# A change to a kernel

A Trainium2 kernel in Tile. Each change is traced through the code before it is run; then its result is given, and at the end why.

## The inputs

From the reference program:

~~~python
D_MODEL = 1024
BATCH = 1
SEQ = 256
DEPTH = 2
GRID_W = 64
CTX_LEN = 256
CHUNK = 64
CONV_K = 7
EPS = 1e-6
F32 = jnp.float32
M_HEADS = 16
M_HEAD_DIM = 64
M_INNER = M_HEADS * M_HEAD_DIM
M_GROUPS = 2
M_STATE = 128
M_CONV_DIM = M_INNER + 2 * M_GROUPS * M_STATE
M_IN = M_INNER + M_CONV_DIM + 2 * M_HEADS
R_HEADS = 16
R_HEAD_DIM = 64
R_W = R_HEADS * R_HEAD_DIM
R_DECAY_LORA = 64
R_AAA_LORA = 64
R_GATE_LORA = 160
R_IN = 3 * R_W + 2 * R_DECAY_LORA + 2 * R_AAA_LORA + R_GATE_LORA
R_GN_EPS = 64e-5
G_HEADS = 8
G_HEAD_DIM = 128
G_W = G_HEADS * G_HEAD_DIM
G_IN = 4 * G_W + 4 * G_HEADS
R_OFF = M_IN
G_OFF = R_OFF + R_IN
GATE_OFF = G_OFF + G_IN
N_IN = GATE_OFF + 3 * D_MODEL
D_FF = 4 * D_MODEL
kernel_name = 'hybrid_ssd_rwkv7_gdn_prefix_dit'
_first_inputs = setup_inputs
_narrow_inputs = setup_inputs
~~~

The reference program's inputs, by name, type and shape:

~~~text
x: float32 [1, 256, 1024]
c: float32 [1, 1024]
ctx: float32 [1, 256, 1024]
c_ctx: float32 [1024]
ada_w: float32 [2, 1024, 6144]
ada_b: float32 [2, 6144]
norm1_g: float32 [2, 1024]
norm2_g: float32 [2, 1024]
final_g: float32 [1024]
w_in: float32 [2, 1024, 13280]
m_conv_w: float32 [2, 7, 1536]
m_conv_b: float32 [2, 1536]
m_a_log: float32 [2, 2, 16]
m_dt_bias: float32 [2, 2, 16]
m_d: float32 [2, 16]
m_norm_g: float32 [2, 1024]
r_mu: float32 [2, 3488]
r_w0: float32 [2, 2, 1024]
r_w2: float32 [2, 2, 64, 1024]
r_a0: float32 [2, 2, 1024]
r_a2: float32 [2, 2, 64, 1024]
r_g2: float32 [2, 160, 1024]
r_k_k: float32 [2, 1024]
r_k_a: float32 [2, 1024]
r_r_k: float32 [2, 16, 64]
r_ln_g: float32 [2, 1024]
r_ln_b: float32 [2, 1024]
g_conv_w: float32 [2, 7, 3072]
g_a_log: float32 [2, 2, 8]
g_dt_bias: float32 [2, 2, 8]
g_norm_g: float32 [2, 128]
w_bm: float32 [2, 1024, 1024]
w_br: float32 [2, 1024, 1024]
w_bg: float32 [2, 1024, 1024]
w_out: float32 [2, 1024, 1024]
w_ff1: float32 [2, 1024, 4096]
w_ff2: float32 [2, 4096, 1024]
~~~

## The kernel

This version passes the check below. Parts that the changes do not touch are left out, as marked.

~~~python
import math
from contextlib import ExitStack
import concourse.bass as bass
import concourse.tile as tile
from concourse import mybir
from concourse.masks import make_identity
F32 = mybir.dt.float32
F32R = mybir.dt.float32r
AF = mybir.ActivationFunctionType
ALU = mybir.AluOpType
AX = mybir.AxisListType
D = 1024
T = 512
NL = 2
# ... lines 15 to 20 left out
    return bass.AP(tensor=base.tensor, offset=base.offset + off, ap=[list(base.ap[0])] + [list(d) for d in dims])
def weave(*parts):
    live = [[g, n, 0] for g, n in parts]
    while live:
        p = min(live, key=lambda e: (e[2] + 0.5) / e[1])
        p[2] += 1
        try:
            next(p[0])
        except StopIteration:
            live.remove(p)
            continue
        yield
# ... lines 33 to 49 stand in the diff
        return (eng or self.nc.vector).tensor_tensor(out=out, in0=a, in1=b, op=op)
    def ts(self, out, a, s1, op0=ALU.mult, s2=None, op1=None, eng=None):
        e = eng or self.nc.vector
        if op1 is None:
            return e.tensor_scalar(out=out, in0=a, scalar1=s1, scalar2=None, op0=op0)
        return e.tensor_scalar(out=out, in0=a, scalar1=s1, scalar2=s2, op0=op0, op1=op1)
    def stt(self, out, a, s, b, op0=ALU.mult, op1=ALU.mult):
        return self.nc.vector.scalar_tensor_tensor(out=out, in0=a, scalar=s, in1=b, op0=op0, op1=op1)
    def mm(self, out, lhsT, rhs, start=True, stop=True, **kw):
        return self.nc.tensor.matmul(out, lhsT, rhs, start=start, stop=stop, **kw)
    def tr(self, out, in_):
        p = in_.shape[0]
        return self.nc.tensor.transpose(out, in_, self.ident[:p, :p])
    def dma(self, out, in_):
        return self.nc.sync.dma_start(out=out, in_=in_)
    def load(self, out, in_):
        return self.nc.sync.dma_start(out=out, in_=in_)
    def gen(self, shape=None, name="gen"):
        return self.ps.tile(shape or [128, 512], F32, tag="gen", name=name)
    def ggen(self, shape, name):
        return self.sp.tile(shape, F32, tag="ggen", name=name, bufs=1)
    def mmt(self, name="mm"):
        return self.mp.tile([128, T], F32, tag="mm", name=name)
# ... lines 73 to 77 left out
        self.tt(out, in_, e, ALU.pow, eng=self.nc.gpsimd)
    def consts(self, sp):
        nc, cp = self.nc, self.cp
# ... lines 81 to 85 left out
        gp = nc.gpsimd
# ... lines 87 to 100 left out
        for h in range(2):
            p = slice(64 * h, 64 * h + 64)
            sel(self.gmask[p, 0, :], 1, -1, ALU.is_ge)
# ... lines 104 to 109 stand in the diff
        self.bones = cp.tile([128, 128], F32, name="bones")
        nc.vector.memset(self.bones, 0.0)
        nc.vector.memset(self.bones[0:64, 0:64], 1.0)
        nc.vector.memset(self.bones[64:128, 64:128], 1.0)
        yi = sp.tile([128, 8, 32], F32, name="yinit")
# ... lines 115 to 124 left out
        I = self.ins
        for li in range(NL):
# ... lines 127 to 129 left out
        ps = self.gen([128, 128], "bps")
# ... lines 131 to 136 left out
    def wblock(self, src, n=128, eng=None):
        w = []
        kk = self.wk
        for k in range(0, 8, kk):
            raw = self.wp.tile([128, kk, n], F32, tag="wraw", name="wraw", bufs=self.raw_bufs)
            self.dma(raw, src[128 * k : 128 * (k + kk)].rearrange("(k p) n -> p k n", p=128))
            hi, lo = self.split(self.wp, raw, [128, kk, n], "w", eng or self.nc.gpsimd)
            w += [(hi[:, i], lo[:, i]) for i in range(kk)]
        return w
    def split(self, pool, raw, shape, tag, eng=None):
        hi = pool.tile(shape, F32R, tag=tag + "hi", name=tag + "hi")
        lo = pool.tile(shape, F32R, tag=tag + "lo", name=tag + "lo")
        self.nc.scalar.copy(hi, raw)
        self.tt(lo, raw, hi.bitcast(F32), ALU.subtract, eng=eng)
        return hi, lo
    def gemm(self, ps, w, a, t0=0, t1=T, m=128):
# ... lines 153 to 158 left out
    def proj(self, li, col, m=128, t0=0, eng=None):
        w = self.wblock(self.ins["w_in"][li][:, col : col + m], m, eng)
        ps = self.mmt("pj")
        self.gemm(ps[0:m, t0:], w, self.h, t0, T, m)
        return ps
    def cond(self, p):
# ... lines 165 to 169 left out
        self.dma(rows[8:16], self.ins["c_ctx"].rearrange("(k p) -> k p", p=128))
        raw = self.gen([128, 16], "craw")
        self.tr(raw, rows)
        t = p.tile([128, 16], F32, name="ctan")
        self.act(t, raw, AF.Tanh, scale=0.5)
        self.stt(t, t, 1.0, raw, ALU.add, ALU.mult)
# ... lines 176 to 198 stand in the diff
            self.tt(self.modT[:, li, 4 * b : 4 * b + 4, :], v, self.bcol[:, o : o + 4].unsqueeze(2).to_broadcast([128, 4, 2]), ALU.add)
            yield
    def token_rms(self, x, pool, t0, n=1.0 / D):
        nc = self.nc
        acc = self.gen(name="nacc")
        for k in range(8):
            sq = pool.tile([128, T], F32, tag="nsq", name="nsq", bufs=3)
# ... lines 206 to 210 left out
        pt = self.gen(name="npt")
        j0 = t0 // 128
# ... lines 213 to 224 left out
    def norm_h(self, li, which, x, pool, t0=0, perm=False, rb=None):
        nc = self.nc
        mt = self.modT[:, li].rearrange("p (s k) m -> p s m k", k=8)
        A = pool.tile([128, 2, 8], F32, tag="nA", name="nA")
        self.stt(A, mt[:, 3 * which + 1], 1.0, self.gain(li, which).unsqueeze(1).to_broadcast([128, 2, 8]), ALU.add, ALU.mult)
        B = mt[:, 3 * which]
        hhi = self.hp.tile([128, 8, T], F32R, tag="hhi", name="hhi")
        hlo = self.hp.tile([128, 8, T], F32R, tag="hlo", name="hlo")
        if rb is None:
            rb = self.token_rms(x, pool, t0)
        for k in range(8):
            t = pool.tile([128, T], F32, tag="nt", name="nt", bufs=3)
            for m, a in ((1, 0), (0, 256)):
                if a < t0:
                    continue
                sl = slice(a, a + 256)
                self.stt(t[:, sl], x[:, k, sl], A[:, m, k : k + 1], rb[:, sl], ALU.mult, ALU.mult)
                src, hi, lo = t[:, sl], hhi[:, k, sl], hlo[:, k, sl]
                if perm and m == 0:
                    src = src.rearrange("p (r c) -> p c r", r=4)
                    hi = hi.rearrange("p (c r) -> p c r", r=4)
                    lo = lo.rearrange("p (c r) -> p c r", r=4)
                self.act(hi, src, AF.Identity, bias=B[:, m, k : k + 1])
                self.stt(lo, src, B[:, m, k : k + 1], hi.bitcast(F32), ALU.add, ALU.subtract)
        return hhi, hlo
    def params(self, li, pp):
        nc, I = self.nc, self.ins
        pt = self.lp.tile([128, 4, 128], F32, name="ptab")
# ... lines 253 to 268 left out
        for nm in ("r_k_k", "r_k_a", "r_ln_g", "r_ln_b"):
# ... lines 270 to 278 left out
        ps = self.gen(name="pps")
# ... lines 280 to 286 left out
        for nm in ("w0", "a0", "mconv", "m_conv_b", "gconv0", "gconv1", "g_norm_g"):
# ... lines 288 to 296 left out
        nc, I = self.nc, self.ins
        lp = self.lp
        raw = sp.tile([128, 8, 128], F32, tag="sraw", name="sraw")
# ... lines 300 to 309 left out
        hi, lo = self.split(sp, raw, [128, 8, 128], "sc")
        yield
        ps = self.mmt("sps")
# ... lines 313 to 328 left out
        self.act(e, e, AF.Exp, scale=-1.0)
# ... lines 330 to 375 left out
        for hf in range(2):
# ... lines 377 to 379 left out
        self.ELB = lp.tile([128, 64, 8], F32, name="ELB")
# ... lines 381 to 383 left out
        self.tokB = lp.tile([128, 4, 128], F32, name="tokB")
        for R, tk in ((R1, self.tokA), (R2, self.tokB)):
# ... lines 386 to 390 left out
        self.necs = lp.tile([128, 2, 4, 8], F32, name="necs")
# ... lines 392 to 396 left out
        for R, tk in ((cs[0:64], self.csM), (dt, self.dtM), (el, self.wM)):
# ... lines 398 to 409 left out
    def shift_mix(self, ps, ti, out, m=128, t0=0):
# ... lines 411 to 427 left out
    def rwkv_lora(self, li, gp):
        nc, I = self.nc, self.ins
        f = lambda ap: ap.bitcast(F32)
        a, b = slice(0, 64), slice(64, 128)
        LS = []
# ... lines 433 to 446 left out
        for hp in range(8):
# ... lines 448 to 464 left out
        nc, I = self.nc, self.ins
        t0 = 256 if li == NL - 1 else 0
# ... lines 467 to 523 left out
        nc, I, rp = self.nc, self.ins, self.rp
        last = li == NL - 1
        R = {}
        tiles = lambda tag: [rp.tile([128, 256], F32, tag=tag, name=tag, bufs=3) for _ in range(2)]
        for nm, i in (("k", 1), ("v", 2), ("r", 0)):
# ... lines 529 to 557 left out
    def rwkv_prep(self, li, hp, q):
        nc, rp = self.nc, self.rp
        skip = q == 0 and li == NL - 1
# ... lines 561 to 567 left out
        S = {}
# ... lines 569 to 587 left out
        PI = rp.tile([128, 2, 8, 33], F32, tag="PI", name="PI")
        self.act(PI, PP, AF.Exp, scale=HALF_W)
        self.act(PP, PP, AF.Exp, scale=-HALF_W)
        yield
        PC = rp.tile([128, 2, 8], F32, tag="PC", name="PC", bufs=3)
        nc.gpsimd.tensor_copy(PC, fap(PP, [[8 * 33 - 32, 2], [33, 8]], 32))
        pi = fap(PI, [[8 * 33 - 1, 2], [33, 8], [1, 32]], 1)
        v4 = lambda ap: ap.rearrange("p (c t) -> p c t", t=32).unsqueeze(1).to_broadcast([ap.shape[0], 2, 8, 32])
        W = rp.tile([128, 2, 2, 8, 64], F32, tag="W", name="W", bufs=3)
        S.update(W=W, PC=PC)
        for e in range(2):
            p = slice(64 * e, 64 * e + 64)
            eng = nc.gpsimd if e else None
# ... lines 601 to 607 left out
        q1 = rp.tile([128, 2, 256], F32, tag="t2", name="q1")
        self.stt(q1, ta, 1.0, bd(kkn), ALU.add, ALU.mult)
        q4 = q1.rearrange("p d (c t) -> p d c t", t=32)
        for d in range(2):
            self.stt(KB[:, d, :, 32:64], q4[:, d], -0.5, PI[:, d, :, 1 - d : 33 - d], ALU.mult, ALU.mult)
        yield
        self.ts(ta, ta, self.ka_h[:, hp : hp + 1], ALU.mult, self.ka_1[:, hp : hp + 1], ALU.add)
        kd = ta
        self.tt(kd, ta, bd(k))
# ... lines 617 to 623 stand in the diff
                for e in range(2):
                    p = slice(64 * e, 64 * e + 64)
                    o = slice(64 - 64 * e, 128 - 64 * e)
                    self.mm(pg[o, c, 0:nw], KB[p, d, c], W[p, e, d, c, 0:nw])
            nc.scalar.copy(SL[:, d], pg[:, :, 0:32])
# ... lines 629 to 641 left out
        if not skip:
            bn = rp.tile([128, 256], F32, tag="vt", name="bn")
            self.tt(bn, kd[:, 0], kd[:, 1], ALU.add)
            self.stt(bn, bn, self.pc["r_r_k"][:, hp : hp + 1], r, ALU.mult, ALU.mult)
            pb = self.gen([128, 256], "bon")
            self.mm(pb, self.bones, bn)
            bT = rp.tile([128, 256], F32, tag="bT", name="bT", bufs=2)
# ... lines 649 to 655 stand in the diff
            for i in range(4):
                self.tr(pk[:, i], KS[:, 8 * g + 2 * i : 8 * g + 2 * i + 2].rearrange("p a b -> p (a b)"))
            kt = KT[:, 8 * g : 8 * g + 8].rearrange("p (i u) k -> p i u k", u=2)
            for u in range(2):
                for e in range(2):
                    o = slice(64 - 64 * e, 128 - 64 * e)
# ... lines 662 to 666 left out
    def rwkv_inv(self, S, q, U):
        nc, rp = self.nc, self.rp
# ... lines 669 to 679 left out
        XT = rp.tile([128, 8, 32], F32, tag="XT", name="XT", bufs=2)
# ... lines 681 to 685 left out
    def rwkv_scan(self, li, hp, q, S, Unext):
        nc, rp = self.nc, self.rp
        skip = q == 0 and li == NL - 1
        U, W, KT, XT, PC = S["U"], S["W"], S["KT"], S["XT"], S["PC"]
        sl = slice(256 * q, 256 * q + 256)
        A = [self.sp.tile([128, 512], F32, tag="sc", name=f"rA{d}") for d in range(2)]
        for s in range(8):
            cc = (s, 7 - s)
            for d in range(2):
# ... lines 695 to 699 left out
                Z = rp.tile([128, 64], F32, tag="Z", name="Z", bufs=2)
# ... lines 701 to 753 left out
        py = self.gen([128, 256], "ryT")
# ... lines 755 to 757 left out
        self.act(yT, py, AF.Identity, bias=self.pc["r_ln_b"][:, hp : hp + 1], scale=self.pc["r_ln_g"][:, hp : hp + 1])
        self.tt(yT, yT, S["bT"], ALU.add, eng=nc.gpsimd)
        self.tt(yT, yT, gT, eng=nc.gpsimd)
        self.dma(self.yD[li][1][128 * hp : 128 * hp + 128, sl], yT)
        yield
    def rwkv_chain(self, li):
# ... lines 764 to 771 left out
        for i in range(n + 2):
            parts = []
            if 1 <= i <= n:
                hp, q = units[i - 1]
                inv = self.rwkv_inv(St[i - 1], q, Us[q])
                next(inv)
            if i >= 2:
                hp, q = units[i - 2]
# ... lines 780 to 782 left out
            if i < n:
                hp, q = units[i]
                parts.append((self.rwkv_prep(li, hp, q), self.N_RA))
                if q == 1 and hp < 7:
                    parts.append((self.rwkv_proj(li, hp + 1), self.N_RP))
            yield from weave(*parts)
            if i < n:
                St[i] = self.S1
    def conv(self, ps, w, b, out, pool, t0=0):
# ... lines 792 to 805 stand in the diff
                self.act(pi[:, s0:], xs(6 - i), AF.Identity, bias=b, scale=w(6 - i))
            if i:
                self.tt(pa, pa, pi[:, s0:], ALU.add, eng=nc.gpsimd)
            else:
                pa = pi[:, s0:]
        acc = pa
        for k in range(0, 7 - n_act):
            self.stt(acc, xs(k), w(k), acc, ALU.mult, ALU.add)
        self.act(xs(0), acc, AF.Tanh)
# ... lines 815 to 821 stand in the diff
        ps = self.proj(li, G_OFF + 128 * ti, 128, a)
        self.conv(ps, lambda k: self.gconv_col(k, ti), None, dst, self.gp, a)
        yield
    def gdn_ss(self, x, a, tag, bufs=1):
        gp = self.gp
        ps = self.ggen([128, 4], "gss")
        sq = gp.tile([128, T], F32, tag="gsq", name="gsq")
        self.act(sq[:, a:], x[:, a:], AF.Square)
        for j in range(a // 128, 4):
            self.mm(ps[:, j : j + 1], sq[:, 128 * j : 128 * j + 128], self.ones[:, 0:1])
        se = gp.tile([128, 4], F32, tag=tag, name=tag, bufs=bufs)
        self.ts(se[:, a // 128 :], ps[:, a // 128 :], EPS, ALU.add)
        return se
    N_GA = 24
    def gdn_prep(self, li, h):
# ... lines 837 to 845 stand in the diff
        E2 = gp.tile([128, 4, 64], F32, tag="gE2", name="gE2")
# ... lines 847 to 853 stand in the diff
                self.tt(E2, E[:, d], ct, ALU.max)
                self.tt(E2, ct, E2, ALU.subtract)
            self.tt(E[:, d], E[:, d], ct, ALU.min)
# ... lines 857 to 863 stand in the diff
        nc.vector.reciprocal(rk2, sk)
        cc = gp.tile([128, 2, 4], F32, tag="gcc", name="gcc", bufs=2)
        ncc = gp.tile([128, 2, 4], F32, tag="gnc", name="gnc")
        for d in range(2):
            self.tt(cc[:, d], self.tokA[:, :, 64 + 32 * d + h], rk2)
        self.ts(ncc, cc, -1.0)
        yield
# ... lines 871 to 877 stand in the diff
            self.tt(Mt[:, d], pg, E2 if d else E[:, 0])
        Mf = Mt.rearrange("p d t l -> p (d t) l")
        self.tt(Mf, Mf, bb(ncc.rearrange("p d t -> p (d t)"), 64))
        md = self.dp.tile([32, 32, 32], F32, tag="gM", name="invM")
        for hf in range(2):
            for u in range(2):
                o = 64 * hf + 32 * u
                b0 = 8 * (2 * hf + u)
                self.dma(md[b0 : b0 + 8].rearrange("b s t -> s b t"), Mf[o : o + 32, :, 32 * u : 32 * u + 32])
# ... lines 887 to 894 stand in the diff
                ed = E[:, d, j0:]
                self.tt(ed, ed, self.gmask[:, d].unsqueeze(1).to_broadcast([128, 4 - j0, 64]), eng=nc.gpsimd)
            yield
            pg = self.ggen([128, 4, 64], "ggr")
# ... lines 899 to 905 stand in the diff
            yield
            yield from self.gdn_conv(li, 16 + h, V)
        yield from weave((self.inverse(md, self.ig, self.dp, "gO", nc.vector), 5), (rest(), 8))
# ... lines 909 to 914 left out
        XT = self.gXT[h % 2]
        for hf in range(2):
# ... lines 917 to 921 left out
        for hf in range(2):
# ... lines 923 to 926 left out
        for hf in range(2):
# ... lines 928 to 931 left out
        for hf in range(2):
# ... lines 933 to 937 left out
        for hf in range(2):
            a, b = 64 * hf, 64 * hf + 32
            nc.scalar.copy(XT[a : a + 32, 0:4, 32:64], po[a : a + 32, 0:4])
            nc.scalar.copy(XT[b : b + 32, 4:8, 0:32], po[b : b + 32, 4:8])
        xb = XT[:, 4:8]
        self.tt(xb, xb, bb(cc[:, 1], 64))
        self.Gs = dict(E=E, XT=XT, cc=cc, qs=qs, nk=nk)
        yield
    N_GB = 4
# ... lines 947 to 953 stand in the diff
        pv = self.ggen([128, 4, 128], "gvt")
        for t in range(4):
            self.tr(pv[:, t], V[:, 128 * t : 128 * t + 128])
        self.tt(nv, pv, nk.unsqueeze(2).to_broadcast([128, 4, 128]))
        yield
# ... lines 959 to 1025 stand in the diff
        a, b, c = (st[:, i, j0:] for i in range(3))
        nc.vector.tensor_reduce(out=a, in_=sq[:, j0:], axis=AX.X, op=ALU.add)
        qv = qs[:, j0:]
        self.tt(b, qv, qv)
        self.stt(a, a, 1.0 / 128, b, ALU.mult, ALU.mult)
        self.ts(a, a, EPS, ALU.add)
# ... lines 1032 to 1038 stand in the diff
            self.tr(py[:, t], osb[:, t])
        yT = gp.tile([128, T], F32, tag="gsq", name="gyT")
        self.stt(yT[:, t0:], py.rearrange("p t v -> p (t v)")[:, t0:], self.pc["g_norm_g"][:, 0:1], zs[:, t0:], ALU.mult, ALU.mult)
# ... lines 1042 to 1044 left out
    def ahead(self, li):
        nc, gp = self.nc, self.gp
        t0 = 256 if li == NL - 1 else 0
# ... lines 1048 to 1050 left out
        for kind, n in todo:
            new = lambda: gp.tile([128, T], F32, tag="gzs", name="ahead")
# ... lines 1053 to 1070 left out
                if n < 8 or n >= 10:
                    self.dma(self.xcD[li][rows, t0:], o[:, t0:])
# ... lines 1073 to 1080 stand in the diff
                yield from self.gdn_prep(li, 0)
            elif h < 8:
                yield from weave((scan, self.N_GS), (self.gdn_prep(li, h), self.N_GA))
            else:
                yield from scan
            yield from weave(*([(self.gdn_prep2(li, h), self.N_GB)] if h < 8 else []), *([(self.gdn_finish(li, h - 1), self.N_GF)] if h else []))
    N_M = 36
    def mamba_chain(self, li):
        units = [(g, q) for g in range(2) for q in range(2)]
        yield from self.mamba_prep(li, *units[0])
        for i, (g, q) in enumerate(units):
            S = self.mS
# ... lines 1093 to 1096 left out
    def mamba_prep(self, li, g, q):
        nc, jp = self.nc, self.jp
        skip = q == 0 and li == NL - 1
        t0 = 256 * q
# ... lines 1101 to 1105 left out
        S = self.mS = {}
        dD, xD = self.dupD[li], self.xcD[li]
# ... lines 1108 to 1111 left out
        if not skip:
            C, X, Z, E, xd = tl([128, 256], "mC"), tl([128, 4, 256], "mX"), tl([128, 4, 256], "mZ"), tl([128, 8, 4, 64], "mE"), tl([128, 4, 512], "mxd")
            S.update(C=C, X=X, Z=Z, E=E, xd=xd)
            for d in range(2):
                src = self.csD[li][32 * d + 8 * g : 32 * d + 8 * g + 8, t0 : t0 + 256].unsqueeze(0).to_broadcast([64, 8, 256])
# ... lines 1117 to 1122 left out
        S.update(xw=xw, Bt=Bt)
# ... lines 1124 to 1152 left out
        skip = q == 0 and li == NL - 1
        t0 = 256 * q
# ... lines 1155 to 1190 left out
        E, X, Z, xd = S["E"], S["X"], S["Z"], S["xd"]
# ... lines 1192 to 1227 left out
    def merge(self, li, m, wn, bp, mixed, first, eng):
        nc, I = self.nc, self.ins
        t0 = 256 if li == NL - 1 else 0
        yhi = self.hp.tile([128, 8, T], F32R, tag="hhi", name="yhi")
        ylo = self.hp.tile([128, 8, T], F32R, tag="hlo", name="ylo")
        for k in range(8):
            y = bp.tile([128, T], F32, tag="yk", name="yk", bufs=2)
            self.dma(y[:, t0:], self.yD[li][m][128 * k : 128 * k + 128, t0:])
            nc.scalar.copy(yhi[:, k, t0:], y[:, t0:])
            self.tt(ylo[:, k, t0:], y[:, t0:], yhi[:, k, t0:].bitcast(F32), ALU.subtract)
            if k % 4 == 3:
                yield
        for n in range(8):
            tg = bp.tile([128, T], F32, tag="tg", name="tg", bufs=2)
            c = 1024 * m + 128 * n
            self.load(tg[:, t0:], self.tD[li][c : c + 128, t0:])
            w = self.wblock(I[wn][li][:, 128 * n : 128 * n + 128], 128, eng())
            ps = self.mmt("yp")
            self.gemm(ps[:, t0:], w, (yhi, ylo), t0, T)
            dst = mixed[:, n, t0:] if first else tg[:, t0:]
            self.stt(dst, tg[:, t0:], 1.0, ps[:, t0:], ALU.add, ALU.mult)
            if not first:
                self.tt(mixed[:, n, t0:], mixed[:, n, t0:], tg[:, t0:], ALU.add)
            yield
    N_G = 10
    def residual(self, li, which, x, n, ps, t0):
        for m, a in ((1, 0), (0, 256)):
            if a >= t0:
# ... lines 1256 to 1266 stand in the diff
                    continue
                src, hi, lo = (z[:, k, a : a + 256] for z in (mixed, mhi, mlo))
                if li % 2 == 1 and a:
                    src = src.rearrange("p (c r) -> p r c", r=4)
                    hi, lo = (z.rearrange("p (r c) -> p r c", r=4) for z in (hi, lo))
                nc.scalar.mul(hi, src, 0.5)
                self.stt(lo, src, 0.5, hi.bitcast(F32), ALU.mult, ALU.subtract)
        yield
        for n in range(8):
            w = self.wblock(I["w_out"][li][:, 128 * n : 128 * n + 128], 128, eng())
            ps = self.mmt("op")
            self.gemm(ps[:, t0:], w, (mhi, mlo), t0, T)
            self.residual(li, 0, x, n, ps, t0)
            yield
    def mlp(self, li, x, mp, eng):
        nc, I = self.nc, self.ins
        t0 = 256 if li == NL - 1 else 0
# ... lines 1284 to 1311 left out
    N_F = 66
    def load_x(self, pool):
        nc = self.nc
        raw = pool.tile([128, 4, D], F32, name="xraw")
# ... lines 1316 to 1325 left out
    def final(self, x, pool):
        nc = self.nc
        rows = pool.tile([8, 128], F32, name="fgr")
        self.dma(rows, self.ins["final_g"].rearrange("(r p) -> r p", p=128))
        pg = self.gen([128, 8], "fgp")
        self.tr(pg, rows)
        fg = pool.tile([128, 8], F32, name="fg")
        nc.vector.tensor_copy(fg, pg)
        rb = self.token_rms(x, pool, 256)
        out = pool.tile([128, 2, D], F32, name="fout")
        for k in range(8):
            xs = x[:, k, 256:]
            self.stt(xs, xs, fg[:, k : k + 1], rb[:, 256:], ALU.mult, ALU.mult)
            ps = self.mmt("fT")
            for j in range(2):
                self.tr(ps[:, 128 * j : 128 * j + 128], xs[:, 128 * j : 128 * j + 128])
            nc.scalar.copy(out[:, :, 128 * k : 128 * k + 128], ps[:, 0:256].rearrange("p (j c) -> p j c", j=2))
        for j in range(2):
            self.dma(self.out[0, 128 * j : 128 * j + 128], out[:, j])
    def run(self):
# ... lines 1346 to 1349 left out
        with ExitStack() as ctx:
            self.dp = ctx.enter_context(tc.tile_pool(name="dram", bufs=4, space=bass.MemoryType.DRAM))
            dp1 = ctx.enter_context(tc.tile_pool(name="dram1", bufs=1, space=bass.MemoryType.DRAM))
# ... lines 1353 to 1361 left out
            xD = dp1.tile([128, 8, T], F32, name="xD")
            self.condD = dp1.tile([128, 8, 32], F32, name="condD")
            self.yinit = dp1.tile([128, 8, 32], F32, name="yinitD")
            self.ps = ctx.enter_context(self.psum("ps", 2))
            lay = [ExitStack() for _ in range(NL)]
# ... lines 1367 to 1373 stand in the diff
                lx = self.load_x(p)
                next(lx)
                self.consts(p)
                self.cond(p)
                drain(lx)
                x = self.x
                rb = self.token_rms(x, p, 0)
                drain(self.ada(0, range(4), p))
                self.condT = None
                self.params(0, p)
# ... lines 1384 to 1389 stand in the diff
                        self.wp = wp
                        s2.enter_context(wr[li])
                        self.sp = s2.enter_context(self.psum(f"sp{li}", 2))
                        self.mp = s2.enter_context(self.psum(f"mp{li}", 1))
                        self.ip = s2.enter_context(self.pool(f"ip{li}"))
                        self.ig = s2.enter_context(self.pool(f"ig{li}"))
                        self.rp = s2.enter_context(self.pool(f"rp{li}"))
# ... lines 1397 to 1420 stand in the diff
                            drain(mc)
                            for m in range(3):
                                self.dump(f"y{li}_{m}", self.yD[li][m])
                            return
                        def two():
# ... lines 1426 to 1465 stand in the diff
            next(g)
        except StopIteration:
            return
        yield
_INS = ["x", "c", "ctx", "c_ctx", "ada_w", "ada_b", "norm1_g", "norm2_g", "final_g", "w_in",
# ... lines 1471 to 1490 left out
~~~

## The check

Each version is built for the chip and then run in the instruction-level simulator with its race detector on. The run must end, and the outputs must be finite and agree with the reference within bounds. A version can fail by a data race, a semaphore race, a deadlock, NaN or inf, wrong values, a read of memory that it has not written, or a refusal by the build. The simulator fills memory that was never written with NaN and refuses most reads of bytes that still belong to an earlier tile. Tile gives a tile its slot at its first write; tiles of one tag take their slots in the order in which the code first writes them, while other ready work may be reordered; a deadlock over slots is found when the kernel is built.

## Change 1, to the kernel above

~~~diff
--- before.py
+++ after.py
@@ -33,17 +33,20 @@
 def drain(g):
     for _ in g:
         pass
+L0, N0, N1, W_S, W_R, W_F, W_G = 3, 16, 20, 24, 400, 48, 195
+W_A = 4
 class Hybrid:
     def __init__(self, tc, ins, out, dbg=None):
         self.tc, self.nc, self.ins, self.out, self.dbg = tc, tc.nc, ins, out, dbg
     def dump(self, name, ap):
         if self.dbg and name in self.dbg:
             self.nc.sync.dma_start(out=self.dbg[name], in_=ap)
-    def pool(self, name, bufs=1, space=None):
-        kw = {} if space is None else {"space": space}
+    def pool(self, name, bufs=1, space=None, **kw):
+        if space is not None:
+            kw["space"] = space
         return self.tc.tile_pool(name=name, bufs=bufs, reuse_waits="tile", **kw)
-    def psum(self, name, bufs):
-        return self.pool(name, bufs, bass.MemoryType.PSUM)
+    def psum(self, name, bufs, **kw):
+        return self.pool(name, bufs, bass.MemoryType.PSUM, **kw)
     def act(self, out, in_, func, bias=0.0, scale=1.0, **kw):
         return self.nc.scalar.activation(out, in_, func, bias=bias, scale=scale, **kw)
     def tt(self, out, a, b, op=ALU.mult, eng=None):
@@ -104,6 +107,8 @@
             sel(self.gmask[p, 1, :], -1, 1, ALU.is_ge)
         sel(self.mmask[0:64, :], 1, -1, ALU.is_ge)
         sel(self.mmask[64:128, :], -1, 1, ALU.is_ge)
+        self.zero = cp.tile([32, 512], mybir.dt.bfloat16, name="zero")
+        nc.vector.memset(self.zero, 0.0)
         self.smask = cp.tile([128, 512], F32, name="smask")
         nc.vector.memset(self.smask, 1.0)
         nc.vector.memset(self.smask.rearrange("p (c k) -> p c k", k=32)[:, :, 0:1], 0.0)
@@ -176,23 +181,24 @@
         for m in range(2):
             self.ts(self.condT[:, :, m], t[:, 8 * m : 8 * m + 8], 0.5)
         self.dma(self.condD, self.condT)
-    def ada(self, li, blocks, pool):
+    def ada(self, li, blocks, pool, bufs=4, tag=None):
         condT = self.condT
         if condT is None:
             condT = pool.tile([128, 8, 32], F32, name="condR")
             self.dma(condT, self.condD)
         for b in blocks:
-            ps = self.gen([128, 128], "adaps")
+            new = (lambda nm: self.gen([128, 128], nm)) if tag is None else (lambda nm: self.sp.tile([128, 4, 128], F32, tag=tag, name=nm)[:, 0])
+            ps = new("adaps")
             for kk in range(4):
-                raw = pool.tile([128, 2, 512], F32, tag="araw", name="araw", bufs=4)
-                self.dma(raw, self.ins["ada_w"][li][256 * kk : 256 * kk + 256, 512 * b : 512 * b + 512].rearrange("(k p) n -> p k n", p=128))
+                raw = pool.tile([128, 2, 512], F32, tag="araw", name="araw", bufs=bufs)
+                (self.nc.gpsimd if tag else self.nc.sync).dma_start(out=raw, in_=self.ins["ada_w"][li][256 * kk : 256 * kk + 256, 512 * b : 512 * b + 512].rearrange("(k p) n -> p k n", p=128))
                 for k in range(2):
                     for j in range(4):
                         self.mm(ps[32 * j : 32 * j + 32, :], condT[:, 2 * kk + k, :], raw[:, k, 128 * j : 128 * j + 128],
                                 start=(kk + k == 0), stop=(kk == 3 and k == 1))
-            S = pool.tile([128, 128], F32, tag="adaS", name="adaS", bufs=2)
+            S = pool.tile([128, 128], F32, tag="adaS", name="adaS", bufs=bufs // 2)
             self.nc.scalar.copy(S, ps)
-            pt = self.gen([128, 128], "adaT")
+            pt = new("adaT")
             self.tr(pt, S)
             v = pt.rearrange("p (j r) -> p j r", r=32)[:, :, 0:2]
             o = 48 * li + 4 * b
@@ -617,7 +623,7 @@
         self.tt(KB[:, :, :, 0:32], kd.rearrange("p d (c t) -> p d c t", t=32), pi)
         yield
         nw = 32 if skip else 64
-        SL = rp.tile([128, 2, 8, 32], F32, tag="SL", name="SL")
+        SL = rp.tile([128, 2, 8, 32], F32, tag="t2", name="SL")
         for d in range(2):
             pg = self.gen([128, 8, 64], "gram")
             for c in range(8):
@@ -649,7 +655,7 @@
             self.tt(bT, pb, v)
             S.update(bT=bT)
         yield
-        KT = rp.tile([128, 16, 64], F32, tag="KT", name="KT", bufs=3)
+        KT = rp.tile([128, 16, 64], F32, tag="KT", name="KT", bufs=2)
         S["KT"] = KT
         for g in range(2):
             pk = self.gen([128, 4, 128], "kt")
@@ -792,14 +798,14 @@
         nc, n_act = self.nc, self.n_act
         s0 = t0 // 256
         ns = 2 - s0
-        x = pool.tile([128, 2, 262], F32, tag="cin", name="cin")
+        x = pool.tile([128, 2, 262], F32, tag="cin", name="cin", bufs=3)
         nc.gpsimd.memset(x[:, s0:, 0:3], 0.0)
         nc.gpsimd.memset(x[:, s0:, 259:262], 0.0)
         nc.scalar.copy(x[:, s0:, 3:259], ps[:, t0:].rearrange("p (s t) -> p s t", s=ns))
         xs = lambda k: x[:, s0:, k : k + 256]
         pa = None
         for i in range(n_act):
-            pi = pool.tile([128, 2, 256], F32, tag="cpr", name="cpr", bufs=2)
+            pi = pool.tile([128, 2, 256], F32, tag="cpr", name="cpr", bufs=3)
             if i or b is None:
                 self.act(pi[:, s0:], xs(6 - i), AF.Copy, scale=w(6 - i))
             else:
@@ -815,7 +821,7 @@
         self.stt(out[:, t0:].rearrange("p (s t) -> p s t", s=ns), xs(0), 1.0, acc, ALU.add, ALU.mult)
     def zsilu(self, li, col, out, t0, pool):
         ps = self.proj(li, col, 128, t0)
-        t = pool.tile([128, T], F32, tag="cpr", name="zt", bufs=2)
+        t = pool.tile([128, T], F32, tag="cpr", name="zt", bufs=3)
         self.act(t[:, t0:], ps[:, t0:], AF.Tanh, scale=0.5)
         self.stt(out[:, t0:], t[:, t0:], 1.0, ps[:, t0:], ALU.add, ALU.mult)
     def gdn_conv(self, li, ti, dst, a=0):
@@ -837,9 +843,10 @@
         nc, gp = self.nc, self.gp
         t0 = 256 if li == NL - 1 else 0
         j0 = t0 // 128
-        KQ = gp.tile([128, 2, T], F32, tag="KQ", name="KQ", bufs=2)
+        K = gp.tile([128, T], F32, tag="gK", name="gK", bufs=2)
+        Q = gp.tile([128, T], F32, tag="gQ", name="gQ")
         V = gp.tile([128, T], F32, tag="gV", name="gV")
-        self.G = (KQ, V)
+        self.G = (K, Q, V)
         row = lambda d: 32 * d + 16 + h
         bb = lambda ap, n: ap.unsqueeze(2).to_broadcast([128, ap.shape[1], n])
         E = gp.tile([128, 2, 4, 64], F32, tag="gE", name="gE", bufs=2)
@@ -847,7 +854,7 @@
         for hf in range(2):
             src = self.csG[li][hf, 16 + h : 64 : 32].rearrange("d t l -> d (t l)").unsqueeze(0).to_broadcast([64, 2, 256])
             self.load(E[64 * hf : 64 * hf + 64].rearrange("p d t l -> p d (t l)"), src)
-        yield from self.gdn_conv(li, 8 + h, KQ[:, 0])
+        yield from self.gdn_conv(li, 8 + h, K)
         for d in range(2):
             ct = bb(self.tokA[:, :, row(d)], 64)
             if d == 1:
@@ -857,7 +864,7 @@
             self.tt(E[:, d], E[:, d], ct, ALU.subtract)
         self.act(E, E, AF.Exp)
         self.act(E2, E2, AF.Exp)
-        sk = self.gdn_ss(KQ[:, 0], 0, "gsk")
+        sk = self.gdn_ss(K, 0, "gsk")
         nk = gp.tile([128, 4], F32, tag="gnk", name="gnk")
         self.rsqrt(nk, sk, 4, 1)
         rk2 = gp.tile([128, 4], F32, tag="grk", name="grk")
@@ -871,7 +878,7 @@
         pg = self.ggen([128, 4, 64], "ggr")
         for c in range(8):
             o = slice(64 * (c % 2), 64 * (c % 2) + 64)
-            kc = KQ[:, 0, 64 * c : 64 * c + 64]
+            kc = K[:, 64 * c : 64 * c + 64]
             self.mm(pg[o, c // 2], kc, kc)
         Mt = gp.tile([128, 2, 4, 64], F32, tag="gMt", name="gMt")
         for d in range(2):
@@ -887,8 +894,8 @@
         yield
         qs = gp.tile([128, 4], F32, tag="gqs", name="gqs", bufs=2)
         def rest():
-            yield from self.gdn_conv(li, h, KQ[:, 1], t0)
-            sq = self.gdn_ss(KQ[:, 1], t0, "gsk")
+            yield from self.gdn_conv(li, h, Q, t0)
+            sq = self.gdn_ss(Q, t0, "gsk")
             self.rsqrt(qs[:, j0:], sq[:, j0:], 4 - j0)
             self.ts(qs[:, j0:], qs[:, j0:], 128.0**-0.5)
             for d in range(2):
@@ -899,7 +906,7 @@
             for c in range(t0 // 64, 8):
                 o = slice(64 * (c % 2), 64 * (c % 2) + 64)
                 kc = slice(64 * c, 64 * c + 64)
-                self.mm(pg[o, c // 2], KQ[:, 0, kc], KQ[:, 1, kc])
+                self.mm(pg[o, c // 2], K[:, kc], Q[:, kc])
             for d in range(2):
                 ed = E[:, d, j0:]
                 self.tt(ed, pg[:, j0:], ed)
@@ -947,7 +954,7 @@
     def gdn_prep2(self, li, h):
         nc, gp = self.nc, self.gp
         t0 = 256 if li == NL - 1 else 0
-        KQ, V = self.G
+        K, Q, V = self.G
         nk = self.Gs["nk"]
         row = lambda d: 32 * d + 16 + h
         nv = gp.tile([128, 4, 128], F32, tag="gnv", name="gnv")
@@ -959,67 +966,72 @@
         KE = gp.tile([128, 2, 4, 128], F32, tag="gKE", name="gKE")
         pk = self.ggen([128, 4, 128], "gkt")
         for t in range(4):
-            self.tr(pk[:, t], KQ[:, 0, 128 * t : 128 * t + 128])
+            self.tr(pk[:, t], K[:, 128 * t : 128 * t + 128])
         for d in range(2):
             self.tt(KE[:, d], pk, self.tokB[:, :, 64 + row(d) : 65 + row(d)].to_broadcast([128, 4, 128]))
-        self.Gs.update(nv=nv, KE=KE, KQ=KQ)
+        wv = self.gwv[h % 2]
+        for hf in range(2):
+            o = slice(64 * hf, 64 * hf + 64)
+            nc.vector.tensor_copy(wv[o, :, hf::2], self.Gs["cc"][o, 0].rearrange("p (q u) -> p q u", q=2))
+        QE = gp.tile([128, 2, T], F32, tag="gQE", name="gQE")
+        a = slice(t0, T)
+        src = self.ecsD[li][16 + h : 64 : 32, a].unsqueeze(0).to_broadcast([128, 2, T - t0])
+        self.load(QE[:, :, a], src)
+        for d in range(2):
+            self.tt(QE[:, d, a], QE[:, d, a], Q[:, a], eng=nc.gpsimd if d else None)
+        self.Gs.update(nv=nv, KE=KE, K=K, QE=QE, wv=wv)
         yield
     N_GS = 8
     def gdn_scan(self, li, h, S_):
         nc, gp = self.nc, self.gp
         last = li == NL - 1
         t0 = 256 if last else 0
-        nv, KE, E, KQ, XT, cc, qs = (S_[n] for n in ("nv", "KE", "E", "KQ", "XT", "cc", "qs"))
+        nv, KE, E, K, QE, XT, qs, wv = (S_[n] for n in ("nv", "KE", "E", "K", "QE", "XT", "qs", "wv"))
         S = gp.tile([128, 2, 128], F32, tag="gS", name="gS")
         nc.gpsimd.memset(S, 0.0)
-        F = [self.sp.tile([128, 4, 128], F32, tag="gsc", name=f"gF{d}") for d in range(2)]
-        osb = gp.tile([128, 4, 128], F32, tag="gos", name="gos")
+        F = self.sp.tile([128, 4, 128], F32, tag="gsc", name="gF")
+        O = self.sp.tile([128, 4, 128], F32, tag="gsc", name="gO")
+        self.mm(O.rearrange("p t v -> p (t v)"), self.zero[:, 0:128], self.zero, start=True, stop=False)
         for q in range(2):
             skip = q == 0 and last
             for s in range(4):
                 R = gp.tile([128, 128], F32, tag="gR", name="gR")
                 VP = gp.tile([128, 128], F32, tag="gVP", name="gVP", bufs=2)
+                D2 = []
                 for d in range(2):
                     c = 4 * q + (s if d == 0 else 3 - s)
-                    t, hf = c // 2, c % 2
-                    o, cl = slice(64 * hf, 64 * hf + 64), slice(64 * c, 64 * c + 64)
-                    f = F[d]
-                    r_ = 32 * d + 16 + h
-                    ec = self.tokB[o, t, r_ : r_ + 1]
-                    self.mm(f[o, 0], KQ[:, 0, cl], S[:, d])
-                    if not skip:
-                        self.mm(f[o, 1], KQ[:, 1, cl], S[:, d])
-                    nec = self.necs[o, d, t, h : h + 1]
-                    self.stt(R[o], f[o, 0], nec, nv[o, t], ALU.mult, ALU.add)
-                    self.mm(f[o, 0], XT[o, 4 * d + t], R[o])
-                    if d == 0:
-                        self.act(VP[o], f[o, 0], AF.Copy, scale=cc[o, 0, t : t + 1])
-                    else:
-                        nc.scalar.copy(VP[o], f[o, 0])
-                    if not skip:
-                        self.mm(f[o, 3], E[o, d, t], VP[o])
-                    if not (q == 1 and s == 3):
-                        self.mm(f[:, 2], KE[o, d, t], VP[o])
-                        e0 = self.ELB[:, r_, c : c + 1]
-                        self.stt(S[:, d], S[:, d], e0, f[:, 2], ALU.mult, ALU.add)
-                    if not skip:
-                        if s < 2:
-                            self.act(osb[o, t], f[o, 1], AF.Copy, scale=ec)
-                        else:
-                            self.stt(osb[o, t], f[o, 1], ec, osb[o, t], ALU.mult, ALU.add)
-                        self.tt(osb[o, t], osb[o, t], f[o, 3], ALU.add)
+                    hf = c % 2
+                    D2.append((d, c, c // 2, slice(64 * hf, 64 * hf + 64), slice(64 * c, 64 * c + 64)))
+                for d, c, t, o, cl in D2:
+                    self.mm(F[o, 0], K[:, cl], S[:, d])
+                if not skip:
+                    for d, c, t, o, cl in D2:
+                        self.mm(O[o, t], QE[:, d, cl], S[:, d], start=False, stop=False)
+                for d, c, t, o, cl in D2:
+                    self.stt(R[o], F[o, 0], self.necs[o, d, t, h : h + 1], nv[o, t], ALU.mult, ALU.add)
+                for d, c, t, o, cl in D2:
+                    self.mm(F[o, 0], XT[o, 4 * d + t], R[o])
+                self.act(VP, F[:, 0], AF.Copy, scale=wv[:, q, s : s + 1])
+                if not (q == 1 and s == 3):
+                    for d, c, t, o, cl in D2:
+                        self.mm(F[:, 1 + d], KE[o, d, t], VP[o])
+                        self.stt(S[:, d], S[:, d], self.ELB[:, 32 * d + 16 + h, c : c + 1], F[:, 1 + d], ALU.mult, ALU.add)
+                if not skip:
+                    for d, c, t, o, cl in D2:
+                        self.mm(O[o, t], E[o, d, t], VP[o], start=False, stop=q == 1 and s == 3)
                 yield
-        self.Go = (osb, qs)
+        self.Go = (O, qs)
     N_GF = 4
     def gdn_finish(self, li, h):
         nc, gp = self.nc, self.gp
         t0 = 256 if li == NL - 1 else 0
-        osb, qs = self.Go
+        O, qs = self.Go
+        osb = gp.tile([128, 4, 128], F32, tag="gos", name="gos")
         zs = gp.tile([128, T], F32, tag="gzs", name="gzs")
         self.zsilu(li, G_OFF + 3072 + 128 * h, zs, t0, gp)
         j0 = t0 // 128
         n = 4 - j0
-        ob = osb[:, j0:]
+        ob = O[:, j0:]
         sq = gp.tile([128, 4, 128], F32, tag="gsq", name="gosq")
         self.act(sq[:, j0:], ob, AF.Square)
         st = gp.tile([128, 3, 4], F32, tag="gst", name="gst")
@@ -1032,7 +1044,7 @@
         self.rsqrt(c, a, n)
         self.tt(c, c, qv)
         yield
-        self.tt(ob, ob, c.unsqueeze(2).to_broadcast([128, n, 128]))
+        self.tt(osb[:, j0:], ob, c.unsqueeze(2).to_broadcast([128, n, 128]))
         yield
         py = self.ggen([128, 4, 128], "gyT")
         for t in range(j0, 4):
@@ -1073,8 +1085,11 @@
             yield
     def gdn_chain(self, li):
         self.gXT = [self.gp.tile([128, 8, 64], F32, name=f"gXT{i}") for i in range(2)]
+        self.gwv = [self.gp.tile([128, 2, 4], F32, name=f"gwv{i}") for i in range(2)]
         for X in self.gXT:
             self.nc.gpsimd.memset(X, 0.0)
+        for X in self.gwv:
+            self.nc.gpsimd.memset(X, 1.0)
         for h in range(9):
             scan = self.gdn_scan(li, h - 1, self.Gs) if h else None
             if h == 0:
@@ -1256,11 +1271,11 @@
                 g = self.modT[:, li, 16 + 24 * which + n, m : m + 1]
                 xs = x[:, n, a : a + 256]
                 self.stt(xs, ps[:, a : a + 256], g, xs, ALU.mult, ALU.add)
-    def w_out(self, li, x, mixed, bp, eng):
+    def w_out(self, li, x, mixed, pool, eng):
         nc, I = self.nc, self.ins
         t0 = 256 if li == NL - 1 else 0
-        mhi = self.hp.tile([128, 8, T], F32R, tag="hhi", name="mhi")
-        mlo = self.hp.tile([128, 8, T], F32R, tag="hlo", name="mlo")
+        mhi = pool.tile([128, 8, T], F32R, name="mhi")
+        mlo = pool.tile([128, 8, T], F32R, name="mlo")
         for k in range(8):
             for a in (0, 256):
                 if a < t0:
@@ -1367,7 +1382,7 @@
             wr = [ExitStack() for _ in range(NL)]
             def open_layer(li):
                 self.lp = lay[li].enter_context(self.pool(f"lp{li}"))
-                wp = wr[li].enter_context(self.pool(f"wr{li}", 3))
+                wp = wr[li].enter_context(self.pool(f"wr{li}", 2))
                 return wp
             wp = open_layer(0)
             with self.pool("nx") as p, self.psum("mn", 2) as self.mp:
@@ -1384,6 +1399,7 @@
                 self.h = self.norm_h(0, 0, x, p, rb=rb)
                 self.dma(xD, x)
             for li in range(dbg.get("layers", NL)):
+                end = ExitStack()
                 with lay[li] as s:
                     with ExitStack() as s2:
                         self.raw_bufs, self.wk, self.n_act = 2, 4, 5
@@ -1397,24 +1413,26 @@
                         rc = self.rwkv_chain(li) if "r" in which else iter(())
                         with self.pool(f"pre{li}") as pre:
                             def first():
-                                yield from self.rwkv_lora(li, pre)
-                                yield from weave((self.rwkv_gates(li, pre), 8), (itake(rc, 16), 16))
-                            drain(weave((self.scalars(li, pre), 24), (first(), 34)))
+                                lo = self.rwkv_lora(li, pre)
+                                yield from itake(lo, L0)
+                                yield from weave((lo, 10 - L0), (itake(rc, N0), N0))
+                                yield from weave((self.rwkv_gates(li, pre), 8), (itake(rc, N1), N1))
+                            drain(weave((self.scalars(li, pre), W_S), (first(), 18 + N0 + N1), (self.ada(li, range(4, 12), pre, 2, "gsc"), W_A)))
                         self.gp = s2.enter_context(self.pool(f"gp{li}"))
                         gc = self.gdn_chain(li) if "g" in which else iter(())
-                        drain(weave((rc, 400), (self.ahead(li), 46), (gc, 208)))
+                        drain(weave((rc, W_R), (self.ahead(li), W_F), (gc, W_G)))
                     mixed_p = s.enter_context(self.pool(f"mx{li}"))
                     mixed = mixed_p.tile([128, 8, T], F32, name="mixed")
                     flip = [0]
                     def eng():
                         flip[0] += 1
                         return nc.vector if li == NL - 1 and flip[0] % 3 == 0 else nc.gpsimd
+                    self.raw_bufs, self.wk, self.n_act = 2, 8, 2
+                    self.wp = s.enter_context(self.pool(f"wm{li}", 2))
+                    bp = s.enter_context(self.pool(f"bp{li}"))
+                    self.mp = s.enter_context(self.psum(f"mq{li}", 2))
                     with ExitStack() as s2:
-                        self.raw_bufs, self.wk, self.n_act = 2, 8, 2
-                        self.wp = s2.enter_context(self.pool(f"wm{li}", 2))
                         self.sp = s2.enter_context(self.psum(f"sq{li}", 4))
-                        self.mp = s2.enter_context(self.psum(f"mq{li}", 2))
-                        bp = s2.enter_context(self.pool(f"bp{li}"))
                         self.jp = s2.enter_context(self.pool(f"jp{li}"))
                         mc = self.mamba_chain(li) if "m" in which else iter(())
                         if stop == f"mix{li}":
@@ -1426,40 +1444,31 @@
                             yield from self.merge(li, 1, "w_br", bp, mixed, True, eng)
                             yield from self.merge(li, 2, "w_bg", bp, mixed, False, eng)
                         drain(weave((mc, 2 * self.N_M), (two(), 2 * self.N_G)))
-                    with ExitStack() as s2:
-                        self.raw_bufs = 3
-                        self.wp = s2.enter_context(self.pool(f"wo{li}", 3))
-                        self.mp = s2.enter_context(self.psum(f"mo{li}", 4))
-                        xp = s2.enter_context(self.pool(f"xp{li}"))
-                        x = xp.tile([128, 8, T], F32, name="x")
-                        self.dma(x, xD)
-                        bp = s2.enter_context(self.pool(f"bo{li}"))
-                        ap = s2.enter_context(self.pool(f"ad{li}"))
-                        ad = self.ada(0, range(4, 12), ap) if li == 0 else iter(())
-                        drain(weave((self.merge(li, 0, "w_bm", bp, mixed, False, eng), self.N_G), (ad, 8)))
-                        drain(self.w_out(li, x, mixed, bp, eng))
-                        self.dump(f"x1_{li}", x)
-                        self.dma(xD, x)
+                    xp = end.enter_context(self.pool(f"xp{li}", side="right"))
+                    wf = end.enter_context(self.pool(f"wf{li}", 3, side="right"))
+                    mf = end.enter_context(self.psum(f"mf{li}", 4, side="right"))
+                    x = xp.tile([128, 8, T], F32, name="x")
+                    self.dma(x, xD)
+                    drain(self.merge(li, 0, "w_bm", bp, mixed, False, eng))
+                    self.raw_bufs, self.wp, self.mp = 3, wf, mf
+                    with self.pool(f"wo{li}") as op:
+                        drain(self.w_out(li, x, mixed, op, eng))
+                    self.dump(f"x1_{li}", x)
                 if li < NL - 1:
                     wp = open_layer(li + 1)
-                with ExitStack() as s2:
-                    self.wp = s2.enter_context(self.pool(f"wf{li}", 3))
-                    self.mp = s2.enter_context(self.psum(f"mf{li}", 4))
-                    xp = s2.enter_context(self.pool(f"xf{li}"))
-                    x = xp.tile([128, 8, T], F32, name="x")
-                    self.dma(x, xD)
-                    mp = s2.enter_context(self.pool(f"fm{li}"))
-                    ap = s2.enter_context(self.pool(f"ae{li}"))
-                    ad = self.ada(1, range(12), ap) if li == 0 else iter(())
-                    if li < NL - 1:
-                        self.params(li + 1, ap)
-                    drain(weave((self.mlp(li, x, mp, eng), self.N_F), (ad, 12)))
-                    self.dump(f"x2_{li}", x)
-                    if li < NL - 1:
-                        self.dma(xD, x)
-                        self.h = self.norm_h(li + 1, 0, x, mp, perm=(li + 1) % 2 == 1)
-                    else:
-                        self.final(x, mp)
+                with end:
+                    with self.pool(f"fm{li}") as mp:
+                        with self.pool(f"ae{li}") as ap:
+                            ad = self.ada(1, range(4), ap) if li == 0 else iter(())
+                            if li < NL - 1:
+                                self.params(li + 1, ap)
+                            drain(weave((self.mlp(li, x, mp, eng), self.N_F), (ad, 4)))
+                        self.dump(f"x2_{li}", x)
+                        if li < NL - 1:
+                            self.dma(xD, x)
+                            self.h = self.norm_h(li + 1, 0, x, mp, perm=(li + 1) % 2 == 1)
+                        else:
+                            self.final(x, mp)
 def itake(g, n):
     for _ in range(n):
         try:
~~~

### Trace

1. Hunks, in order:
- Weave constants.
- `pool`/`psum` forward keywords such as `side`.
- New bf16 `zero` [32,512].
- `ada` gains `bufs` and `tag`, with PSUM tag "gsc" and gpsimd DMA.
- `SL` moves to tag "t2"; `KT` goes from 3 to 2 slots.
- `cin` and `cpr` get 3 slots.
- `KQ` splits into `K` (2 slots) and `Q` (1 slot).
- `gdn_prep2` builds `wv` and `QE`.
- `gdn_scan` is rewritten over `F` and an accumulating bank `O`; `gdn_finish` reads `O`.
- `gwv` is memset to 1.
- `w_out` takes its own pool.
- `wr` goes from 3 to 2 slots.
- `run` moves `ada`, and opens `xp`, `wf` and `mf` on the right.

2. `ada`: is every block of `modT` written before it is read? Blocks 0..3 of layer 0 run in "nx". Blocks 4..11 of each layer run in `pre`, and blocks 0..3 of layer 1 run beside the first `mlp`. `norm_h(1, 0)` reads columns 0..15, which are blocks 0..3. Residual gates start at column 16 (block 4), and norm2 reads columns 24..39. All are traced earlier. `condT` is None by then, so `condR` is loaded from `condD`. Closed.

3. `ada` PSUM: a "gsc" tile is 4*128*4 = 2048 bytes, one bank, and slice `[:, 0]` is [128,128]. The four j outputs lie in four quadrants, so `start` at kk=k=0 clears only its own quadrant. `adaps` is copied to `S` before `adaT` is written. The layer's PSUM is ps 2, sc 2, ggen 1, gsc 2, mp 1: eight banks.

4. `O` accumulation: `self.mm(O..., self.zero[:, 0:128], self.zero, start=True, stop=False)` has K=32, M=128, N=512. It clears and then sets the bits of all quadrants and columns, with zeros as data. Every later `O[o, t]` write has `start=False`, so it adds. `F` matmuls start groups, but in another bank. The Trainium skill's PSUM page says a `first_mm` clears only its own bank, and that `last_mm` has no effect, so on the chip the regions that never get `stop` are still readable. Closed.

5. Do different row tiles collide in one bank? At q=0, s=0: d=0 has c=0 (lower half), d=1 has c=3 (upper half). At s=1: c=1 upper, c=2 lower. At q=1, s=3: c=7 upper, c=4 lower. The parities always differ, so the `XT` and `E` matmuls from row tiles 0 and 64 write disjoint quadrants, which the PSUM page measures as clean. `F[:, 1 + d]` is harder: both d write all quadrants of bank F from different row tiles. Between them stands the `stt` reading `F[:, 1]`. Tile serializes same-bank pairs across two engines, so the d=1 matmul waits for that read, which waits for the first matmul. Closed.

6. Arithmetic: the old code multiplied `Q^T S` by `ec` per token. The new one scales `Q` columns by `ecsD` rows 16+h and 48+h, the same rows `r_` names. The writer of `ecsD` stands on left-out lines; nothing printed contradicts it. For VP, at s the half hf=s%2 needs `cc[o,0,2q+s//2]`; `wv[o, :, hf::2]` receives positions s=hf and hf+2 with u=0 and 1. The other half keeps the memset 1.0, matching the old plain copy for d=1. `R` and `F[:, 0]` are written on both halves before the full-width `act`. Matches.

7. Layer 1: `Q` and `QE` are written from t0=256. With q=0 skipped, `O` reads and writes use c from 4 on, and finish reads `O[:, 2:]`. `osb[:, j0:]` is written before the transposes of t from j0. No unwritten byte is met.

8. Lifetimes: `scan(h-1)` runs with `prep(h)`, then `prep2(h)` with `finish(h-1)`. `QE`, `KE` and `nv` have one slot and are rewritten after that scan. `Q` is last read by `prep2(h-1)`, before `prep(h)` writes it. `K`, `E` and `qs` have two slots. `gwv[h%2]` was last read two heads before. `F` and `O` take both gsc slots, and `O` is read by finish before the next scan's first write. No cycle.

9. `KT` with two slots: `prep(i+2)` writes a third tile while `scan(i)` still reads the first. Can that lock? The blocked instructions are copies out of `pk`, which can hold both "gen" banks. The remaining steps of `scan(i)` use "sc" banks, `U`, `W`, `XT`, `Z`, all from earlier iterations, and the printed gen use `ryT` comes after the steps. Other ready work may pass, so KT(i) is released. The middle lines of the scan are left out, so this stays the chief residue. At i=0 and 1 a slot is free.

10. `SL` on "t2": 2*8*32*4 = 2048 bytes, equal to `q1`. `q1`'s last reads write `KB`, which feeds the gram whose copy first writes `SL`. Later readers of `SL` are partly unseen, but the single slot was already there. Closed on the printed lines.

11. `wr` at 2: wk=4 makes two `whi` and two `wlo` tiles per `wblock`, exactly the slots. `proj` consumes them in `gemm` with no yield between. Lora's own use is left out.

12. `first`: rc starts after 3 of lora's 10 yields. If two are setup, the third ends hp=0, the only head whose lora output 36 rc steps read. The yields are not printed, but 10 fits 2+8. Gates feed `gT` in the scan, which starts at i=2.

13. Pools: PSUM has ps 2, mq 2, then sq 4; sq closes before mf takes 4 from the right. Left and right stacks each close in LIFO order. `x` stays resident from `w_out` through `mlp`, and `xD` is rewritten before the next layer reads it. SBUF in the gdn phase: +4192 (cin), +2048 (cpr), +4096 (QE), +1024 (zero), +64 (gwv), against −2048 (KQ), −2048 (SL), −4096 (KT), −4096 (wr). That is a net −864 bytes. In `w_out`, the countable parts are hp 32K, mx 16K, wm 24K, bp 8K, wo 32K and right side 52K, 164 KiB, with modest lp and consts beside them. This fits the 208.

14. Operands: `ob` is the only PSUM input of its `tensor_tensor`, and gpsimd touches only SBUF (`QE`, `Q`). Legal.

15. Weighing: no certain fault is found. The riskiest new access is the third `KT` write while both gen banks may be held; the scan steps' use of "sc" tiles lets it release. For the new `O` bank, the zero matmul with `start=True` opens the accumulation. The forecast is a pass, with the unseen lines as the residue.

Verdict before the run: it passes the check (chance of passing: 79 in 100).

### Result

The version passed the check.

## Why change 1 passed

A near version failed with a data race:

~~~text
PsumBankConflict: PSUM bank conflict (core 0): PE WRITE(gF_3718) and the earlier PE WRITE(gF_3718) both use PSUM bank 3, partitions 0-31, and nothing orders them: the earlier instruction is PE instruction #1476 and engine PE is only synchronized with PE instructions through #1467. PSUM collision: two Tensor Engine matmuls from different row tiles (stationary operands at SBUF partitions 0 and 64, tiling mode 64x128) write the same PSUM bank quadrant (partitions 0-127 and 0-127) without ordering. The PE array runs different row tiles of one tiling mode concurrently; on trn2 this is NRT error 1004 (PSUM_COLLISION) at 4 or more fp32 columns per matmul and silently wrong sums at 1-2 columns.
[cut]
~~~

From that version to this one (the hunks that bear on the fault; 7 others are left out):

~~~diff
--- before.py
+++ after.py
@@ -1015,9 +1016,8 @@
                     for d, c, t, o, cl in D2:
                         self.mm(F[:, 1 + d], KE[o, d, t], VP[o])
-                    for d, c, t, o, cl in D2:
                         self.stt(S[:, d], S[:, d], self.ELB[:, 32 * d + 16 + h, c : c + 1], F[:, 1 + d], ALU.mult, ALU.add)
                 if not skip:
                     for d, c, t, o, cl in D2:
-                        self.mm(O[o, t], E[o, d, t], VP[o], start=False, stop=s >= 2)
+                        self.mm(O[o, t], E[o, d, t], VP[o], start=False, stop=q == 1 and s == 3)
                 yield
         self.Go = (O, qs)
~~~

The tightest place is bank `F` in `gdn_scan`. For d=0 and d=1 the chunks have opposite parity, so `self.mm(F[:, 1 + d], KE[o, d, t], VP[o])` takes its stationary operand from partitions 0 and 64: two row tiles, each writing all 128 partitions of one bank.

In this version the `stt` that reads `F[:, 1 + d]` stands inside the same loop. The d=1 matmul writes the bank that the d=0 `stt` on the Vector engine reads, so it waits for that read, and the read waits for the d=0 matmul. The two matmuls are thereby ordered.

The near version had a second `for d, c, t, o, cl in D2:` before the `stt`, so both matmuls were issued back to back. Its message names two PE writes of `gF_3718` in bank 3, stationary partitions 0 and 64, "tiling mode 64x128", each on partitions 0-127: this pair by shape. Queue order did not count as order.

The rule is in the message and in the PSUM skill page: different row tiles must not write one bank and quadrant at once. The half-width `XT` and `E` writes to `F[o, 0]` and `O[o, t]` go to disjoint quadrants. For row tiles the page measures a collision only within one bank and quadrant, though the AWS guide it quotes states the limit per bank; the simulator reports none for these writes.

The trace in hindsight. Step 5 decided it: it named the pair and the `stt` between them. Its "which the PSUM page measures as clean" is too strong: the page measures disjoint quadrants as clean for two different engines, not for two TensorE row tiles.

Step 6 holds at "receives positions s=hf and hf+2 with u=0 and 1". `u` counts within q: for q=1 the lower half at s=0 is chunk 4, t=2, which is q=1, u=0, as needed.

Step 8's "take both gsc slots" agrees with "gsc 2" in step 3. Step 9's "all from earlier iterations" does not hold for `Z` and the "sc" tiles, which `rwkv_scan` allocates itself.

Steps 9, 11 and 12 rested on left-out lines or guessed yields, as did the `ecsD` writer in step 6. The pass settles the doubts over `KT`, `wr`, the lora start and the space sums for this build and simulator run; a chip run is not run.

To carry over. When matmuls of two chains are regrouped, check each pair from different row tiles of one tiling mode that writes the same PSUM bank and quadrants: something that orders them, here the other engine's access, must still stand between them, since TensorE queue order alone does not separate row tiles.
